# Rescheduling of the weight-split hand-offs between engines, gate and evacuation slots, the meta-token score matmul, and PSUM bank use around the first FFN-up iterations

A Trainium2 kernel in raw Bass, reviewed for correctness before it was run.

## The reference

~~~python
import math
import jax, jax.numpy as jnp
from jax import lax
import numpy as np
D_MODEL = 2048
BATCH = 1
SEQ = 256
DEPTH = 1
N_META = 16
D_MIX = D_MODEL
DA_HEADS = 8
DA_HEAD_DIM = 64
DA_WIDTH = DA_HEADS * 2 * DA_HEAD_DIM
GLA_HEADS = 4
GLA_WIDTH = D_MIX - DA_WIDTH
GLA_HEAD_V = GLA_WIDTH // GLA_HEADS
GLA_KEY_WIDTH = GLA_WIDTH // 2
GLA_HEAD_K = GLA_KEY_WIDTH // GLA_HEADS
GLA_GATE_RANK = 16
GLA_GATE_NORM = 16.0
GLA_CHUNK = 64
Q_BLOCK = 128
D_FF = 5632
CONV_W = 3
EPS = 1e-6
IN_SPLITS = (DA_WIDTH, DA_WIDTH, DA_WIDTH, GLA_KEY_WIDTH, GLA_KEY_WIDTH, GLA_WIDTH, GLA_WIDTH, GLA_GATE_RANK)
IN_COLS = sum(IN_SPLITS)
kernel_name = "hymba_diffattn_gla_convffn_trunk"
def rmsnorm(x, g):
    xf = x.astype(jnp.float32)
    y = xf * lax.rsqrt(jnp.mean(xf * xf, axis=-1, keepdims=True) + EPS) * g.astype(jnp.float32)
    return y.astype(x.dtype)
def split_cols(p):
    idx = np.cumsum(IN_SPLITS)[:-1].tolist()
    return jnp.split(p, idx, axis=-1)
def diff_attention(q, k, v, lam, subln_g, lam_init):
    dtype = q.dtype
    B, L, _ = q.shape
    Lp = -(-L // Q_BLOCK) * Q_BLOCK
    nb = Lp // Q_BLOCK
    pad = ((0, 0), (0, Lp - L), (0, 0))
    q = jnp.pad(q.astype(jnp.float32), pad).reshape(B, Lp, DA_HEADS, 2, DA_HEAD_DIM).transpose(0, 2, 3, 1, 4)
    k = jnp.pad(k.astype(jnp.float32), pad).reshape(B, Lp, DA_HEADS, 2, DA_HEAD_DIM).transpose(0, 2, 3, 1, 4)
    v = jnp.pad(v.astype(jnp.float32), pad).reshape(B, Lp, DA_HEADS, 2 * DA_HEAD_DIM).transpose(0, 2, 1, 3)
    q_blocks = q.reshape(B, DA_HEADS, 2, nb, Q_BLOCK, DA_HEAD_DIM).transpose(3, 0, 1, 2, 4, 5)
    kpos = jnp.arange(Lp)
    scale = DA_HEAD_DIM ** -0.5
    def block(args):
        qb, blk = args
        s = jnp.einsum('bhcqd,bhckd->bhcqk', qb, k) * scale
        qpos = blk * Q_BLOCK + jnp.arange(Q_BLOCK)
        mask = kpos[None, :] <= qpos[:, None]
        s = jnp.where(mask, s, -jnp.inf)
        p = jax.nn.softmax(s, axis=-1)
        p_diff = p[:, :, 0] - lam * p[:, :, 1]
        return jnp.einsum('bhqk,bhke->bhqe', p_diff, v)
    o = lax.map(block, (q_blocks, jnp.arange(nb)))
    o = o.transpose(1, 0, 3, 2, 4).reshape(B, Lp, DA_HEADS, 2 * DA_HEAD_DIM)[:, :L]
    o = rmsnorm(o, subln_g) * (1.0 - lam_init)
    return o.reshape(B, L, DA_WIDTH).astype(dtype)
def gla(q, k, v, g_out, gate_lr, w2, b2, norm_g):
    dtype = v.dtype
    B, L, _ = v.shape
    f32 = jnp.float32
    gk = jax.nn.log_sigmoid(gate_lr.astype(f32) @ w2.astype(f32) + b2.astype(f32)) / GLA_GATE_NORM
    P = GLA_CHUNK - N_META
    T = P + L
    N = T // GLA_CHUNK
    pad = ((0, 0), (P, 0), (0, 0))
    def chunks(t, hd):
        t = jnp.pad(t.astype(f32), pad).reshape(B, N, GLA_CHUNK, GLA_HEADS, hd)
        return t.transpose(0, 3, 1, 2, 4)
    qc = chunks(q, GLA_HEAD_K) * (GLA_HEAD_K ** -0.5)
    kc = chunks(k, GLA_HEAD_K)
    vc = chunks(v, GLA_HEAD_V)
    gc = chunks(gk, GLA_HEAD_K)
    b = jnp.cumsum(gc, axis=3)
    q_in = qc * jnp.exp(b)
    k_in = kc * jnp.exp(-b)
    A = jnp.einsum('bhnid,bhnjd->bhnij', q_in, k_in)
    tril = jnp.tril(jnp.ones((GLA_CHUNK, GLA_CHUNK), dtype=bool))
    A = jnp.where(tril, A, 0.0)
    o_intra = jnp.einsum('bhnij,bhnjv->bhniv', A, vc)
    b_last = b[:, :, :, -1:, :]
    chunk_kv = jnp.einsum('bhncd,bhncv->bhndv', kc * jnp.exp(b_last - b), vc)
    decay = jnp.exp(b_last[:, :, :, 0, :])
    def step(S, inp):
        dec, kv = inp
        return dec[..., None] * S + kv, S
    S0 = jnp.zeros((B, GLA_HEADS, GLA_HEAD_K, GLA_HEAD_V), f32)
    _, S_prev = lax.scan(step, S0, (jnp.moveaxis(decay, 2, 0), jnp.moveaxis(chunk_kv, 2, 0)))
    S_prev = jnp.moveaxis(S_prev, 0, 2)
    o_inter = jnp.einsum('bhncd,bhndv->bhncv', q_in, S_prev)
    o = (o_intra + o_inter).transpose(0, 2, 3, 1, 4).reshape(B, T, GLA_HEADS, GLA_HEAD_V)[:, P:]
    o = rmsnorm(o, norm_g).reshape(B, L, GLA_WIDTH)
    return (o * jax.nn.silu(g_out.astype(f32))).astype(dtype)
def conv_ffn(h, w_up, conv_w, conv_b, w_down):
    L = h.shape[1]
    u = h @ w_up
    up = jnp.pad(u, ((0, 0), (CONV_W - 1, 0), (0, 0)))
    uc = conv_b + sum(conv_w[i] * up[:, i:i + L] for i in range(CONV_W))
    a, val = jnp.split(uc, 2, axis=-1)
    return (jax.nn.silu(a) * val) @ w_down
def setup_inputs(seed: int = 0) -> dict:
    key = jax.random.key(seed)
    ks = jax.random.split(key, 20)
    f32 = jnp.float32
    def nrm(k, shape, scale):
        return jax.random.normal(k, shape, f32) * scale
    def gain(k, shape):
        return 1.0 + 0.05 * jax.random.normal(k, shape, f32)
    return {
        "x": nrm(ks[0], (BATCH, SEQ, D_MODEL), 1.0),
        "meta_tokens": nrm(ks[1], (N_META, D_MODEL), 1.0),
        "pre_mix_g": gain(ks[2], (DEPTH, D_MODEL)),
        "w_in": nrm(ks[3], (DEPTH, D_MODEL, IN_COLS), D_MODEL ** -0.5),
        "da_lambda": nrm(ks[4], (DEPTH, 4, DA_HEAD_DIM), 0.1),
        "da_subln_g": gain(ks[5], (DEPTH, 2 * DA_HEAD_DIM)),
        "gla_gate_w2": nrm(ks[6], (DEPTH, GLA_GATE_RANK, GLA_KEY_WIDTH), GLA_GATE_RANK ** -0.5),
        "gla_gate_b": nrm(ks[7], (DEPTH, GLA_KEY_WIDTH), 0.01),
        "gla_norm_g": gain(ks[8], (DEPTH, GLA_HEAD_V)),
        "w_out": nrm(ks[9], (DEPTH, D_MIX, D_MODEL), D_MIX ** -0.5),
        "post_mix_g": gain(ks[10], (DEPTH, D_MODEL)),
        "pre_ffn_g": gain(ks[11], (DEPTH, D_MODEL)),
        "w_up": nrm(ks[12], (DEPTH, D_MODEL, 2 * D_FF), D_MODEL ** -0.5),
        "conv_w": nrm(ks[13], (DEPTH, CONV_W, 2 * D_FF), CONV_W ** -0.5),
        "conv_b": nrm(ks[14], (DEPTH, 2 * D_FF), 0.01),
        "w_down": nrm(ks[15], (DEPTH, D_FF, D_MODEL), D_FF ** -0.5),
        "post_ffn_g": gain(ks[16], (DEPTH, D_MODEL)),
    }
def reference(x, meta_tokens, pre_mix_g, w_in, da_lambda, da_subln_g, gla_gate_w2, gla_gate_b,
              gla_norm_g, w_out, post_mix_g, pre_ffn_g, w_up, conv_w, conv_b, w_down, post_ffn_g):
    B = x.shape[0]
    meta = jnp.broadcast_to(meta_tokens.astype(x.dtype)[None], (B, N_META, D_MODEL))
    h_res = jnp.concatenate([meta, x], axis=1)
    for l in range(DEPTH):
        lam_init = 0.8 - 0.6 * math.exp(-0.3 * l)
        h = rmsnorm(h_res, pre_mix_g[l])
        q_da, k_da, v_da, q_g, k_g, v_g, g_g, lr_g = split_cols(h @ w_in[l])
        lamv = da_lambda[l].astype(jnp.float32)
        lam = jnp.exp(jnp.sum(lamv[0] * lamv[1])) - jnp.exp(jnp.sum(lamv[2] * lamv[3])) + lam_init
        o_da = diff_attention(q_da, k_da, v_da, lam, da_subln_g[l], lam_init)
        o_gla = gla(q_g, k_g, v_g, g_g, lr_g, gla_gate_w2[l], gla_gate_b[l], gla_norm_g[l])
        y = jnp.concatenate([o_da, o_gla], axis=-1) @ w_out[l]
        h_res = h_res + rmsnorm(y, post_mix_g[l])
        h = rmsnorm(h_res, pre_ffn_g[l])
        y = conv_ffn(h, w_up[l], conv_w[l], conv_b[l], w_down[l])
        h_res = h_res + rmsnorm(y, post_ffn_g[l])
    return h_res[:, N_META:]
_drawn_inputs = setup_inputs
def setup_inputs(seed=0):
    import zlib
    import numpy as np
    out = dict(_drawn_inputs(seed))
    spreads = {}
    factors = {'da_lambda': 133.296, 'gla_gate_b': 26.087, 'conv_b': 7.014}
    for name, (base, spread) in spreads.items():
        noise = np.random.default_rng([zlib.crc32(name.encode()), seed]).standard_normal(out[name].shape)
        drawn = base * np.exp(spread * noise) if base else spread * noise
        out[name] = __import__('jax').numpy.asarray(drawn.astype(out[name].dtype))
    for name, factor in factors.items():
        out[name] = (out[name] * factor).astype(out[name].dtype)
    return out
~~~

## The kernel before

This version passed the check below.

Parts that the change does not touch are left out, as marked.

~~~python
import math
from contextlib import ExitStack
import concourse.bass as bass
from concourse import mybir
ALU = mybir.AluOpType
ACT = mybir.ActivationFunctionType
AX = mybir.AxisListType
F32 = mybir.dt.float32
F32R = mybir.dt.float32r
BF16 = mybir.dt.bfloat16
P = 128
EPS = 1e-6
MASKED = -1e30
BIGGEST = 3e38
CHUNK = 1024
RAW = 8
SPLIT = 4
STREAM_LEAD = 4
SIDE = 4
BANK = 512
def lo_on_vector(j):
    return j % 2 == 0
# ... lines 23 to 47 left out
BANKS_OF = {"x_rms": 1, "lr": 1, "gates": 1, "scores": 3, "probs_T": 2,
            "attend": 1, "c_scores": 2, "c_T": 1, "c_attend": 1, "c_attend_rest": 0, "c_sums": 1, "m_sums": 1, "da_o_T": 1, "v_T": 2, "k_T": 2, "kv": 2, "gla_o": 2,
            "gla_o_T": 2}
C_BASE = 61
X_RMS_SLOT, LR_SLOT = 8, 9
FIRST_LO = 12
N_WARM = 12
SCAN_SLOTS = (14, 16, 20, 22)
M_SLOT = 92
# ... lines 57 to 60 left out
def trunk(nc, features, columns, lr_columns, w_in, da_lambda, gate_rows, w_out, w_up, w_down, post_ffn_g,
# ... lines 62 to 65 left out
    KT = d_model // P
    CONV_TAPS = 3
    Q0 = n_meta - (CONV_TAPS - 1)
    NQ = n_tok - Q0
# ... lines 70 to 80 left out
    NM = n_meta - Q0
    NF = d_ff // P
    N_A, N_S = n_meta + P, 2 * n_meta + 3 * P
# ... lines 84 to 93 left out
    T_Q, T_K, T_V = 0, n_da, 2 * n_da
    T_QG, T_KG, T_VG, T_GG = 24, 28, 32, 40
    N_PROJ = 48
# ... lines 97 to 106 left out
    N_UP = d_ff // 256
# ... lines 108 to 110 left out
    N_BEFORE_UP = 2 * len(pairs) + KT
    N_OUT = (OUT1 - IN1) // RAW
# ... lines 113 to 118 left out
    with ExitStack() as ctx:
        def sb(name, shape, dt=F32):
            return ctx.enter_context(nc.sbuf_tensor(name, shape, dt))
        def sem(name):
            return ctx.enter_context(nc.semaphore(name))
        psum = ctx.enter_context(nc.psum_tensor("psum", [P, 8, BANK], F32))
# ... lines 125 to 127 left out
        A_ROW = 288
# ... lines 129 to 141 left out
        NCONV = 2 * d_ff // P
        NPAR = 3 * KT + 4 + 2 + 1
# ... lines 144 to 176 left out
        TEMP = 6304
# ... lines 178 to 185 left out
        G_PRE, G_POST, G_FFN, G_GATEB, G_NORM, G_SUB = 0, KT, 2 * KT, 3 * KT, 3 * KT + 4, 3 * KT + 6
# ... lines 187 to 209 left out
        KV_AT = ((1, 0), (0, 0), (1, 1), (0, 1))
        def halos(t, col):
            return tile(t, 8).rearrange("p (h t) -> p h t", h=8)[:, :, col:col + NM]
        z_all = tile(32, 4).rearrange("p (h t) -> p h t", h=n_gla)
        az_all = tile(36, 4).rearrange("p (h t) -> p h t", h=n_gla)
        b_rel, e_pos, e_neg, e_dec, q_in, k_in, k_dec = (tile(T_V + n) for n in range(7))
        states = tile(T_K, 4)[:, 0:4 * dv].rearrange("p (c v) -> p c v", c=4)
        k_nat = tile(T_K + 4, 2)[:, 0:3 * P].rearrange("p (t k) -> p t k", t=3)
        a_T = tile(T_K + 6)
        vg_nat = carve(3 * dv).rearrange("p (t v) -> p t v", t=3)
        og = pv_buf[:, 0:2 * dv].rearrange("p (t v) -> p t v", t=2)
        sq_junk = carve(dv)
        assert used[0] == TEMP >= 3 * d_model
# ... lines 223 to 237 left out
        F_PIECES = [slice(n * BANK, m * BANK) for n, m in ((0, 2), (2, 4), (4, 5), (5, 6), (6, 7), (7, 8))]
# ... lines 239 to 270 left out
        y_squared = sem("y_squared")
        y_summed, y_half_made, eps_made = sem("y_summed"), sem("y_half_made"), sem("eps_made")
        y_sums_full, y_root_made, y_rstd_made, row_full = (
            sem(n) for n in ("y_sums_full", "y_root_made", "y_rstd_made", "row_full"))
        y_scaled, x1_ready = sem("y_scaled"), sem("x1_ready")
        nat_full, nat_free, nat_squared = sem("nat_full"), sem("nat_free"), sem("nat_squared")
        halo_summed, halo_full, x1_ms_ready, x1_root_made, x1_rstd_made, x1_row_full = (
            sem(n) for n in ("halo_summed", "halo_full", "x1_ms_ready", "x1_root_made", "x1_rstd_made", "x1_row_full"))
        tap_done, conv_step, conv_done, silu_done, act_made = (
            sem(n) for n in ("tap_done", "conv_step", "conv_done", "silu_done", "act_made"))
        d_hi_ready, d_ready = sem("d_hi_ready"), sem("d_ready")
        banks_done = sem("banks_done")
        f_ss_ready, f_ms_ready, f_rms_ready, f_recip, f_gained, f_scaled, f_done, f_done_p, stored = (
            sem(n) for n in ("f_ss_ready", "f_ms_ready", "f_rms_ready", "f_recip", "f_gained", "f_scaled",
                             "f_done", "f_done_p", "stored"))
        XT_PARTS = ((0, 2), (2, 4), (4, 8), (8, 12), (12, 16))
        PART_OF = {k0: n for n, (k0, _) in enumerate(XT_PARTS)}
        def lo_ready(j):
            return lo_ready_v if lo_on_vector(j) else lo_ready_p
        def load_chunk(sp, src, rev, j, first_round=False):
            if not first_round:
                sp.wait_ge(lo_ready(j), rev * 4 + (j // 2 - 3))
            dst = raw[:, j, :]
            if len(src.shape) == 3:
                dst = dst.rearrange("p (k n) -> p k n", k=4)
            sp.dma_start(dst, src).then_inc(raw_landed[j], 16)
        def split_hi(eng, rev, j, first=False):
            eng.wait_ge(raw_landed[j], rev * 16 + 16)
            if not first:
                eng.wait_ge(chunk_used, rev * RAW + (j - SPLIT + 1))
            eng.activation(w_hi[:, j % SPLIT, :], raw[:, j, :], ACT.Copy).then_inc(hi_ready, 1)
        def split_lo(eng, rev, j):
            eng.wait_ge(hi_ready, rev * RAW + (j + 1))
            eng.tensor_tensor(w_lo[:, j % SPLIT, :], raw[:, j, :], w_hi[:, j % SPLIT, :], ALU.subtract)\
               .then_inc(lo_ready(j), 1)
        def await_split(pe, rev, j):
            pe.wait_ge(lo_ready(j), rev * 4 + (j // 2 + 1))
        def project_chunk(pe, rev, j, bank, t0, t1, await_tile=None, k0=None):
            await_split(pe, rev, j)
            for kk in range(4):
# ... lines 311 to 313 left out
                for m in range(2):
                    cols = slice(kk * 2 * P + m * P, kk * 2 * P + (m + 1) * P)
                    for step, (w, a) in enumerate(((w_hi, a_hi), (w_lo, a_hi), (w_hi, a_lo))):
                        mm = pe.matmul(psum[:, bank + m, 0:t1 - t0], w[:, j % SPLIT, cols], a[:, k, t0:t1],
                                       start=(k == 0 and step == 0), stop=(k == KT - 1 and step == 2))
            mm.then_inc(chunk_used, 1)
        def turn(step, n=0):
            return first_turn[step] + n
# ... lines 322 to 334 left out
        GROUPS = ((0, P), (P, 2 * P), (NQ - P, NQ))
        SUMS = 260
# ... lines 337 to 350 left out
        META = slice(64, 64 + n_meta)
        TOKENS = ((0, n_meta), (n_meta, n_meta + P), (n_meta + P, n_tok))
        QUERIES = ((0, NM), (NM, NM + P), (NM + P, NQ))
        DA_Q = ((n_meta, n_meta + P, 0, N_A), (n_meta + P, n_tok, N_A, N_S))
# ... lines 355 to 402 left out
        def _(pool):
# ... lines 404 to 408 left out
            masked(ident[:], 0.0, [[-1, P]], 0, 1, ALU.not_equal, 1.0).then_inc(consts_made, 1)
            pool.memset(ones[:], 1.0).then_inc(consts_made, 1)
            pool.memset(tail_gained[:], 0.0).then_inc(consts_made, 1)
            masked(causal[:], 0.0, [[-1, P]], 0, 1, ALU.is_ge, MASKED).then_inc(consts_made, 1)
            pool.memset(eps[:], EPS).then_inc(eps_made, 1)
            link(pool.memset(scan_keep[:], 1.0))
            pool.memset(scan_keep[:, n_meta:n_tok].rearrange("p (c t) -> p c t", t=64)[:, :, 0:1], 0.0)\
                .then_inc(consts_made, 1)
            link(masked(block_T[:], 1.0, [[1, P]], 0, -1, ALU.is_ge, 0.0))
            pool.memset(block_T[0:64, 64:P], 0.0).then_inc(consts_made, 1)
            masked(c_mask[:], 0.0, [[-1, n_meta]], Q0, 1, ALU.is_ge, MASKED).then_inc(consts_made, 1)
            pool.memset(tile(T_VG - 1)[:, n_tok - META.start:n_tok], 0.0).then_inc(consts_made, 1)
            pool.wait_ge(lo_ready_p, FIRST_LO // 2)
            for slot in range(STREAM_LEAD, IN1):
                ahead = slot + STREAM_LEAD
                if ahead >= FIRST_LO and not lo_on_vector(ahead):
                    split_lo(pool, ahead // RAW, ahead % RAW)
                if slot == LR_SLOT:
                    pool.wait_ge(ss_summed, 1)
                    pool.memset(v_meta_rows, 0.0).then_inc(meta_zeroed, 1)
                    pool.memset(pT_meta_rows, 0.0).then_inc(meta_zeroed, 1)
                for hd in range(n_gla):
                    if slot == min(84 + 4 * hd, IN1 - 1):
                        pool.wait_ge(silu_ready, hd + 1)
                        for v in range(2):
                            await_evacuated(pool, ("gla_o_T", hd), v)
                            t = T_VG + 2 * hd + v
                            pool.tensor_tensor(tile(t)[:, NM:NQ], tile(t)[:, NM:NQ],
                                               tile(T_GG + 2 * hd + v)[:, n_meta:n_tok], ALU.mult).then_inc(gated, 1)
                        if hd >= n_gla - 2:
                            heads = slice(0, 2 * hd + 2) if hd == n_gla - 2 else slice(2 * hd, 2 * hd + 2)
                            pool.wait_ge(m_written, 1)
                            pool.tensor_tensor(halos(T_VG, 0)[:, heads], halos(T_VG, 0)[:, heads],
                                               halos(T_GG, Q0)[:, heads], ALU.mult).then_inc(gated, 1)
            with pool.Fori(0, (OUT1 - IN1) // RAW) as i:
                for j in range(RAW):
                    if not lo_on_vector(j):
                        split_lo(pool, i + (IN1 + j + STREAM_LEAD) // RAW, (j + STREAM_LEAD) % RAW)
            with pool.Fori(0, N_UP) as i:
                for j in range(RAW):
                    if not lo_on_vector(j):
# ... lines 450 to 457 left out
            for n in (1, 2):
                pool.wait_ge(f_scaled, n)
                cols = F_PIECES[n]
                pool.tensor_tensor(y_out[:, cols], y_out[:, cols], x1_flat[:, cols], ALU.add).then_inc(f_done_p, 1)
        @block.scalar
        def _(act_e):
# ... lines 464 to 470 left out
            def first_half_hi(half):
                act_e.wait_ge(raw_landed[0] if half else first_landed, 16)
                cols = slice(half * BANK, (half + 1) * BANK)
                act_e.activation(w_hi[:, 0, cols], raw[:, 0, cols], ACT.Copy).then_inc(hi_ready if half else first_hi, 1)
            for k in range(KT):
                if k in PART_OF:
# ... lines 477 to 484 left out
            def heads_hi(g):
                act_e.wait_ge(chunk_used, IN1 - 3 + g)
                for k in range(4 * g, 4 * g + 4):
                    if k < n_da:
                        await_evacuated(act_e, ("da_o_T", k))
                        act_e.wait_ge(c_written, 1)
                    else:
                        act_e.wait_ge(gated, 7 if k < KT - 2 else 10)
                    copy(a_hi[:, k, 0:NQ], heads_tile(k)).then_inc(a_hi_ready, 1)
            for slot in range(IN1):
# ... lines 495 to 503 left out
                         .then_inc(free(step), 1)
                if slot == LR_SLOT + 1:
                    act_e.preload_act_table_set("natural_log_exp_and_others")
                    act_e.wait_ge(lam_sums, 1)
                    act_e.activation(lam2[:], lam2[:], ACT.Exp).then_inc(lam_exps, 1)
                    act_e.wait_ge(par_ready, 1)
                    for hd in range(n_gla):
                        await_evacuated(act_e, ("gates", hd))
                    link(act_e.activation(az_all, z_all, ACT.Abs))
                    link(act_e.activation(az_all, az_all, ACT.Exp, scale=-1.0))
                if slot == LR_SLOT + 2:
                    act_e.activation(az_all, az_all, ACT.Ln, bias=1.0).then_inc(soft_ready, 1)
                for h in range(n_da):
                    lag = slot - da_base(h)
                    if lag == 7:
                        await_evacuated(act_e, ("attend", h))
                        for t in range(2):
# ... lines 521 to 565 left out
                for hd in range(n_gla):
                    lag = slot - gla_base(hd)
                    if lag == 0:
# ... lines 569 to 573 left out
                        for v in range(2):
                            await_full(act_e, step, v)
                            src = psum[:, bank_of(step, v), 0:3 * P].rearrange("p (t e) -> p t e", t=3)
                            copy(vg_nat[:, 1:3, v * P:(v + 1) * P], src[:, 1:3, :])
                            copy(vg_nat[64:P, 0, v * P:(v + 1) * P], src[64:P, 0, :]).then_inc(free(step, v), 1)
                    if lag == 3:
                        step = ("k_T", hd)
                        await_full(act_e, step, 0)
                        src = psum[:, bank_of(step), 0:3 * P].rearrange("p (t e) -> p t e", t=3)
                        copy(k_nat[:, 1:3, :], src[:, 1:3, :])
                        copy(k_nat[META, 0, :], src[META, 0, :]).then_inc(free(step), 1)
                    if lag == 7:
                        step = ("gla_o", hd)
                        await_full(act_e, step, 0)
                        src = psum[:, bank_of(step), :].rearrange("p (t v) -> p t v", t=2)
                        for t in range(2):
                            link(act_e.activation(sq_junk, src[:, t, :], ACT.Square, accum_out=og_ss[:, t:t + 1]))
                        copy(og, src).then_inc(free(step), 1)
                    if lag == 8:
                        act_e.wait_ge(og_ms_ready, hd + 1)
# ... lines 594 to 599 left out
                for hd in range(n_gla):
                    if slot == 83 + 4 * hd:
                        act_e.wait_ge(tiles_evacuated, 2 * (20 + hd) + 2)
                        g = tile(T_GG + 2 * hd, 2).rearrange("p (v t) -> p v t", v=2)[:, :, Q0:n_tok]
                        act_e.activation(g, g, ACT.Silu).then_inc(silu_ready, 1)
# ... lines 605 to 608 left out
            def out_half(i, half):
                for j in range(4 * half, 4 * half + 4):
                    if j % 4 == 3:
                        act_e.wait_ge(chunk_used, i * RAW + (IN1 + j + 1))
                        act_e.wait_ge(y_summed, i * 2 + (half + 2))
                        for n, m in enumerate((1, 0)):
                            if m == 0:
                                act_e.wait_ge(tiles_evacuated, i * 4 + (2 * len(pairs) + 2 * half + 1))
                            act_e.activation(y_sq[:, m, :], psum[:, 2 * half + m, 0:NQ], ACT.Square)\
                                 .then_inc(y_squared, 1)
# ... lines 619 to 627 left out
            act_e.activation(y_sq[:, 0, :], psum[:, 2, 0:NQ], ACT.Square).then_inc(y_squared, 1)
            act_e.wait_ge(chunk_used, OUT1)
            act_e.activation(y_sq[:, 1, :], psum[:, 3, 0:NQ], ACT.Square).then_inc(y_squared, 1)
            act_e.wait_ge(eps_made, 1)
            act_e.wait_ge(y_sums_full, 1)
            act_e.activation(y_root[:], psum[:, ROW_BANK, SUMS:SUMS + 3], ACT.Sqrt, scale=1.0 / d_model, bias=eps[:])\
                 .then_inc(y_root_made, 1)
            act_e.dma_start(g_row, post_ffn_g[0:1, :].to_broadcast([P, d_model])).then_inc(g_row_landed, 16)
            def up_hi(k):
                act_e.wait_ge(x1_ready, k + 1 if k < 2 else k // 2 + 2)
                act_e.activation(a_hi[:, k, 0:NQ], xT[:, k, Q0:n_tok], ACT.Copy, scale=par_col(G_FFN + k))\
                    .then_inc(a_hi_ready, 1)
            def natural(n):
                act_e.wait_ge(nat_full, n + 1)
                src = psum[:, nat_bank(n), :]
                act_e.activation(nat_junk[:, n * BANK:(n + 1) * BANK], src, ACT.Square, accum_out=x1_ss[:, n % 2, n // 2:n // 2 + 1])\
                    .then_inc(nat_squared, 1)
                copy(x1_nat[:, n % 2, (n // 2) * BANK:(n // 2 + 1) * BANK], src).then_inc(nat_free, 1)
            def split_ahead_up(i, j):
                split_hi(act_e, i + (OUT1 + j + STREAM_LEAD) // RAW, (j + STREAM_LEAD) % RAW)
            def conv_current(i, half, c_sb_new=False):
                for m in range(2):
                    t = 2 * half + m
                    act_e.wait_ge(tiles_evacuated, i * 4 + (N_BEFORE_UP + t + 1))
                    if not c_sb_new:
                        act_e.wait_ge(act_made, i * 2)
# ... lines 654 to 660 left out
            def up_iteration(i, last=False):
                for half in range(2):
                    for j in range(4 * half, 4 * half + 4):
                        split_ahead_up(i, j)
                        if last and j == 4:
                            act_e.wait_ge(chunk_used, UP1 - 3)
                            for kt in range(2):
                                down_hi(kt, kt)
                    conv_current(i, half)
            def down_hi(kt, slot):
                act_e.wait_ge(act_made, kt + 1)
                copy(d_hi[:, slot, :], act[:, bass.ds(kt * seq, seq)]).then_inc(d_hi_ready, 1)
            up_hi(0)
            up_hi(1)
            split_hi(act_e, OUT1 // RAW, 3)
            for k in range(2, 6):
                up_hi(k)
            split_ahead_up(0, 0)
            up_hi(6)
            up_hi(7)
            natural(0)
# ... lines 682 to 759 left out
        def _(dve):
# ... lines 761 to 768 left out
                x_lo(k)
            def heads_lo(g):
                for k in range(4 * g, 4 * g + 4):
                    dve.wait_ge(a_hi_ready, k + 1)
                    dve.tensor_tensor(a_lo[:, k, 0:NQ], heads_tile(k), a_hi[:, k, 0:NQ], ALU.subtract)\
                        .then_inc(a_ready, 1)
            for slot in range(IN1):
                ahead = slot + STREAM_LEAD
                if lo_on_vector(ahead) or ahead < FIRST_LO:
                    split_lo(dve, ahead // RAW, ahead % RAW)
                if 2 <= slot < 5:
                    dve.wait_ge(ss_ready, slot)
                    link(dve.tensor_tensor(x_sq_groups[:, 0], x_sq_groups[:, 0], x_sq_groups[:, slot - 1], ALU.add))
                if slot == 4:
                    link(dve.tensor_tensor(x_sq[:, 0:2], x_sq[:, 0:2], x_sq[:, 2:4], ALU.add))
# ... lines 784 to 795 left out
                    link(dve.tensor_tensor(lamb[:, :, 0, :], lamb[:, :, 0, :], lamb[:, :, 1, :], ALU.mult))
                    dve.tensor_reduce(lam2[:], lamb[:, :, 0, :], AX.X, ALU.add).then_inc(lam_sums, 1)
                if slot == LR_SLOT + 2:
                    dve.wait_ge(lam_exps, 1)
                    link(dve.tensor_tensor(neg_lam[:], lam2[:, 1:2], lam2[:, 0:1], ALU.subtract))
                    link(dve.tensor_scalar(neg_lam[:], neg_lam[:], lam_init, None, ALU.subtract))
                if slot == 5 or slot % 4 == 3 and slot > 3:
                    p = slot // 4 if slot % 4 == 3 else 0
                    _, t0, kind = pairs[p]
                    a = Q0 if kind == "q" else 0
                    dve.wait_ge(chunk_used, 4 * p + 4)
                    for m in range(2):
                        dst, src = tile(t0 + m)[:, a:n_tok], psum[:, 2 * (p % 2) + m, 0:n_tok - a]
                        if p < 2:
                            dve.tensor_copy(dst, src).then_inc(tiles_evacuated, 1)
                        else:
                            dve.tensor_tensor(dst, src, rb[:, a:n_tok], ALU.mult).then_inc(tiles_evacuated, 1)
                if slot == X_RMS_SLOT:
                    await_evacuated(dve, ("x_rms", 0))
                    link(dve.reciprocal(rb[:], rb[:]))
                if slot == LR_SLOT:
                    step = ("lr", 0)
                    await_full(dve, step)
                    dve.tensor_tensor(lrT[:], psum[:, bank_of(step), 0:n_tok], rb[:], ALU.mult).then_inc(free(step), 1)
                if slot == LR_SLOT + 1:
                    for hd in range(n_gla):
                        step = ("gates", hd)
                        await_full(dve, step)
                        dve.tensor_scalar(z_all[:, hd, :], psum[:, bank_of(step), 0:n_tok], par_col(G_GATEB + hd), None,
                                          ALU.add).then_inc(free(step), 1)
                if slot == LR_SLOT + 2:
                    dve.wait_ge(tiles_evacuated, 4)
                    for p in range(2):
                        _, t0, kind = pairs[p]
                        a = Q0 if kind == "q" else 0
                        for m in range(2):
                            dst = tile(t0 + m)[:, a:n_tok]
                            dve.tensor_tensor(dst, dst, rb[:, a:n_tok], ALU.mult).then_inc(first_scaled, 1)
                if slot == LR_SLOT + 3:
                    dve.wait_ge(soft_ready, 1)
                    link(dve.scalar_tensor_tensor(out=z_all, in0=z_all, scalar=0.0, in1=az_all, op0=ALU.min,
                                                  op1=ALU.subtract))
                if slot in SCAN_SLOTS:
                    hd = SCAN_SLOTS.index(slot)
                    dve.wait_ge(consts_made, 5)
# ... lines 841 to 1013 left out
            heads_lo(3)
            def split_ahead_out(i, half):
                for j in range(4 * half, 4 * half + 4):
                    if lo_on_vector(j):
                        split_lo(dve, i + (IN1 + j + STREAM_LEAD) // RAW, (j + STREAM_LEAD) % RAW)
            def evacuate_y(i, t):
                dve.tensor_scalar(proj[:, bass.ds(i * 4 * n_tok + (T_QG + t) * n_tok, NQ)], psum[:, t, 0:NQ],
                                  par[:, bass.ds(i * 4 + (G_POST + t), 1)], None, ALU.mult).then_inc(tiles_evacuated, 1)
            def out_half(i, half):
                split_ahead_out(i, half)
                dve.wait_ge(chunk_used, i * RAW + (IN1 + 4 * half + 4))
                evacuate_y(i, 2 * half)
                dve.wait_ge(y_squared, i * 4 + (2 * half + 1))
                evacuate_y(i, 2 * half + 1)
                dve.wait_ge(y_squared, i * 4 + (2 * half + 2))
                dve.wait_ge(y_summed, i * 2 + (half + 2))
                dve.tensor_tensor(y_acc, y_acc, y_sq, ALU.add).then_inc(y_summed, 1)
            with dve.Fori(0, N_OUT - 1) as i:
                out_half(i, 0)
                out_half(i, 1)
            out_half(N_OUT - 1, 0)
            split_ahead_out(N_OUT - 1, 1)
            dve.wait_ge(y_summed, 1 + KT // 2)
            link(dve.tensor_tensor(y_acc[:, 0, :], y_acc[:, 0, :], y_acc[:, 1, :], ALU.add))
            dve.wait_ge(y_squared, KT - 1)
            dve.tensor_tensor(y_acc[:, 0, :], y_acc[:, 0, :], y_sq[:, 0, :], ALU.add).then_inc(y_summed, 1)
            evacuate_y(N_OUT - 1, 2)
            dve.wait_ge(y_squared, KT)
# ... lines 1042 to 1053 left out
            def add_x(a, b, n):
# ... lines 1055 to 1057 left out
                dve.tensor_tensor(x1, x1, psum[:, bank:bank + b - a, 0:NQ], ALU.add).then_inc(x1_ready, 1)
            def split_ahead_up(i, j):
                if lo_on_vector(j):
                    split_lo(dve, i + (OUT1 + j + STREAM_LEAD) // RAW, (j + STREAM_LEAD) % RAW)
            dve.wait_ge(y_root_made, 1)
            dve.reciprocal(y_rstd[:], y_root[:]).then_inc(y_rstd_made, 1)
            dve.wait_ge(tiles_evacuated, N_BEFORE_UP)
            dve.wait_ge(row_full, 1)
            for k in range(2):
                scale_y(k, k + 1, k + 1)
                add_x(k, k + 1, k + 1)
            for g in range(1, KT // 2):
                scale_y(2 * g, 2 * g + 2, g + 2)
                up_lo(2 * g - 2)
                add_x(2 * g, 2 * g + 2, g + 2)
                up_lo(2 * g - 1)
                if g == 4:
                    split_ahead_up(0, 0)
                if g == 6:
                    split_ahead_up(0, 2)
            up_lo(KT - 2)
            up_lo(KT - 1)
            halo = xT[:, :, Q0:n_meta]
            link(dve.tensor_tensor(halo_sq[:], halo, halo, ALU.mult))
            dve.tensor_reduce(halo_ss[:], halo_sq[:].rearrange("p k t -> p t k"), AX.X, ALU.add).then_inc(halo_summed, 1)
            def evacuate_up(i, half, used, u_sb_new=False, bank=0):
                dve.wait_ge(chunk_used, i * RAW + (OUT1 + used))
                for m in range(2):
                    t = 2 * half + m
                    if not u_sb_new:
                        dve.wait_ge(conv_done, i * 4 + (t - 1))
                    dve.tensor_tensor(u_sb[:, m, :], psum[:, (bank or 2 * half) + m, 0:NQ], rb2[:], ALU.mult)\
                        .then_inc(tiles_evacuated, 1)
                for m in range(2):
                    t = 2 * half + m
                    w = i * 2 + (m + NF * half)
                    dve.wait_ge(tiles_evacuated, i * 4 + (N_BEFORE_UP + t + 1))
                    dve.wait_ge(tap_done, i * 4 + (t + 1))
                    dve.scalar_tensor_tensor(out=c_sb[:, t, :], in0=u_sb[:, m, 1:1 + seq], scalar=tap(1, w),
# ... lines 1097 to 1122 left out
            dve.tensor_reduce(x1_rstd[:, 0:2], x1_ss[:], AX.X, ALU.add).then_inc(x1_ms_ready, 1)
            split_ahead_up(1, 0)
            dve.wait_ge(x1_root_made, 1)
            dve.reciprocal(x1_rstd[0:NM, 2:3], x1_rstd[0:NM, 2:3])
            dve.reciprocal(x1_rstd[:, 0:2], x1_rstd[:, 0:2]).then_inc(x1_rstd_made, 1)
            dve.wait_ge(x1_row_full, 1)
            link(dve.tensor_copy(rb2[:], psum[:, NAT_BANK, 0:NQ]))
            evacuate_up(0, 0, RAW - 1, u_sb_new=True)
            evacuate_up(0, 1, RAW)
            gate_up(0)
            split_ahead_up(1, 2)
            evacuate_up(1, 0, 4, bank=Y2_BANK)
            split_ahead_up(1, 4)
            split_ahead_up(1, 6)
            evacuate_up(1, 1, 8)
            gate_up(1)
            with dve.Fori(2, N_UP - 1) as i:
                up_iteration(i)
            up_iteration(N_UP - 1, last=True)
            dve.wait_ge(act_made, 2 * N_UP)
            with dve.Fori(0, (DOWN1 - UP1) // RAW - 1) as i:
# ... lines 1144 to 1187 left out
        def _(pe):
# ... lines 1189 to 1193 left out
            def gla_transposes(bank, t):
                return transposes(bank, [(0, proj[:, t * n_tok - 64:t * n_tok + 64])] +
                                  [(n * P, tile(t)[:, TOKENS[n][0]:TOKENS[n][1]]) for n in (1, 2)])
            def busy(bank, n):
                for _ in range(n):
                    pe.matmul(psum[:, bank, 0:P], ones[:], ident[:], start=True, stop=True)
# ... lines 1200 to 1303 left out
            def v_T(step):
                hd = step[1]
                pe.wait_ge(tiles_evacuated, 2 * (14 + hd + 2 * (hd // 2)) + 2)
                if hd == 0:
                    pe.wait_ge(consts_made, 8)
# ... lines 1309 to 1311 left out
            def k_T(step):
                hd = step[1]
                pe.wait_ge(qk_ready, hd + 1)
                await_free(pe, step, 0)
                gla_transposes(bank_of(step), T_V + 6).then_inc(full(step), 1)
                await_free(pe, step, 1)
                bank = bank_of(step, 1)
                pe.matmul(psum[META, bank, 2 * P:2 * P + NM], k_in[:, 0:n_meta], q_in[:, Q0:n_meta], start=True, stop=True)
                for r, (a, b) in enumerate(TOKENS[1:]):
                    mm = pe.matmul(psum[:, bank, r * P:(r + 1) * P], k_in[:, a:b], q_in[:, a:b], start=True, stop=True)
                mm.then_inc(full(step, 1), 1)
            def kv(step):
                hd = step[1]
                await_evacuated(pe, ("v_T", hd), 0)
# ... lines 1326 to 1369 left out
            busy(3, N_WARM)
            def early_chunk(j, bank, t0):
                for step, (w, a) in enumerate(((w_hi, a_hi), (w_lo, a_hi), (w_hi, a_lo))):
                    if step == 1:
                        await_split(pe, 0, j)
                    for kk in range(4):
# ... lines 1376 to 1384 left out
                        for m in range(2):
                            cols = slice(kk * 2 * P + m * P, kk * 2 * P + (m + 1) * P)
                            mm = pe.matmul(psum[:, bank + m, 0:n_tok - t0], w[:, j % SPLIT, cols], a[:, k, t0:n_tok],
                                           start=(k == 0 and step == 0), stop=(k == KT - 1 and step == 2))
                mm.then_inc(chunk_used, 1)
            for slot in range(IN1):
                p, kind = slot // 4, pairs[slot // 4][2]
                t0 = Q0 if kind == "q" else 0
                if slot % 4 == 0 and p >= 2:
                    pe.wait_ge(tiles_evacuated, 2 * (p - 1))
                if slot < 6:
                    early_chunk(slot, 2 * p, t0)
# ... lines 1397 to 1400 left out
            def out_chunk(i, j):
                half = j // 4
                if j % 4 == 0:
                    pe.wait_ge(tiles_evacuated, i * 4 + (2 * len(pairs) + 2 * half - 2))
                    pe.wait_ge(y_summed, i * 2 + (half + 1))
                project_chunk(pe, i + IN1 // RAW, j, 2 * half, 0, NQ, lambda k: pe.wait_ge(a_ready, k + 1))
            with pe.Fori(0, N_OUT - 1) as i:
                for j in range(RAW):
# ... lines 1409 to 1411 left out
            def product(bank, j, kk, m, k, ncol):
# ... lines 1413 to 1416 left out
                return mm
            await_split(pe, OUT1 // RAW - 1, RAW - 1)
            for m in range(2):
                for kk in range(4):
                    mm = product(2 + m, RAW - 1, kk, m, KT - 4 + kk, NQ)
                mm.then_inc(y_half_made if m == 0 else chunk_used, 1)
            for b in range(SIDE):
                pe.wait_ge(side_free[b], (turns - b + SIDE - 1) // SIDE)
            def token_sums(n, squares):
                for c, (a, b) in enumerate(GROUPS):
                    mm = pe.matmul(psum[:, ROW_BANK, SUMS + c:SUMS + c + 1], squares[:, a:b], ones[:, 0:1],
                                   start=(n == 0 and c == 0), stop=(n == 1 and c == 2))
                return mm
            pe.wait_ge(y_summed, 2 + KT // 2)
            token_sums(0, y_acc[:, 0, :])
            busy(Y2_BANK, 2)
            pe.wait_ge(y_squared, KT)
            token_sums(1, y_sq[:, 1, :]).then_inc(y_sums_full, 1)
            busy(Y2_BANK, 3)
            pe.wait_ge(y_rstd_made, 1)
            spread(ROW_BANK, slice(2 * P, NQ), y_rstd[:, 2:3])
            for c in range(2):
                mm = spread(ROW_BANK, slice(c * P, (c + 1) * P), y_rstd[:, c:c + 1])
            mm.then_inc(row_full, 1)
            busy(NAT_BANK, 6)
            def up_chunk(i, j, bank=0):
                if j % 4 == 0:
                    pe.wait_ge(tiles_evacuated, i * 4 + (N_BEFORE_UP + 2 * (j // 4) - 2))
                project_chunk(pe, i + OUT1 // RAW, j, bank or 2 * (j // 4), 0, NQ)
            def natural(n):
                if n not in (0, 7):
                    pe.wait_ge(nat_free, n)
                t0 = n_meta + (n % 2) * P
                transposes(nat_bank(n), [(kk * P, xT[:, 4 * (n // 2) + kk, t0:t0 + P]) for kk in range(4)])\
                    .then_inc(nat_full, 1)
            pe.wait_ge(tiles_evacuated, N_BEFORE_UP)
            for j in range(2):
                await_split(pe, OUT1 // RAW, j)
            for kk in range(4):
                pe.wait_ge(a_hi_ready, KT + kk + 1)
                for step, (w, a) in enumerate(((w_hi, a_hi), (w_lo, a_hi), (w_hi, a_lo))):
                    if step == 2:
                        pe.wait_ge(a_ready, KT + kk + 1)
                    for j in range(2):
# ... lines 1461 to 1464 left out
                        if kk == 3 and step == 2:
                            mm.then_inc(chunk_used, 1)
            natural(0)
            for j in range(2, RAW):
                project_chunk(pe, OUT1 // RAW, j, 2 * (j % 2), 0, NQ,
                              None if j % 2 else lambda k: pe.wait_ge(a_ready, KT + k + 1), k0=4 * (j // 2))
                natural(j - 1)
            natural(7)
            pe.wait_ge(nat_free, 7)
            pe.wait_ge(halo_summed, 1)
            for j in range(RAW):
                if j < 4:
                    project_chunk(pe, OUT1 // RAW + 1, j, Y2_BANK, 0, NQ)
                else:
                    up_chunk(1, j)
                if j == 0:
                    pe.matmul(psum[0:NM, NAT_BANK, SUMS:SUMS + 1], halo_ss[:], ones[:, 0:1], start=True, stop=True)\
                        .then_inc(halo_full, 1)
                if j == 1:
                    pe.wait_ge(x1_rstd_made, 1)
                    spread(NAT_BANK, slice(0, NM), x1_rstd[0:NM, 2:3])
# ... lines 1486 to 1491 left out
            def down_chunk(i, j, first=False):
                await_split(pe, i + UP1 // RAW, j)
                pe.wait_ge(d_ready, i * 4 + (j // 2 + 1))
                for t in range(2):
                    for n in range(2):
                        bank = 4 * t + 2 * (j % 2) + n
                        for s, (a, w) in enumerate(((d_hi, w_hi), (d_lo, w_hi), (d_hi, w_lo))):
                            mm = pe.matmul(psum[:, bank, :], a[:, j // 2, t * P:(t + 1) * P],
                                           w[:, j % SPLIT, n * BANK:(n + 1) * BANK],
                                           start=(first and s == 0), stop=False)
                mm.then_inc(chunk_used, 1)
            pe.wait_ge(tiles_evacuated, N_BEFORE_UP + 2 * NF - 2)
            for b in range(SIDE):
                pe.wait_ge(side_free[b], (turns - b + SIDE - 1) // SIDE)
            for j in range(RAW):
                if j == 1:
                    pe.wait_ge(tiles_evacuated, N_BEFORE_UP + 2 * NF)
                down_chunk(0, j, first=(j < 2))
            N_DOWN = (DOWN1 - UP1) // RAW
# ... lines 1511 to 1528 left out
def kernel(**inputs):
# ... lines 1530 to 1554 left out
    for name, a in laid.items():
        a = np.ascontiguousarray(a)
        arrays[f"in_{name}"] = a
        args.append(nc.dram_tensor(f"in_{name}", a.shape, mybir.dt.from_np(a.dtype), kind="ExternalInput").ap())
    shape = tuple(given["x"].shape)
    out = nc.dram_tensor("out_0", shape, F32, kind="ExternalOutput").ap()
# ... lines 1561 to 1564 left out
~~~

## The change

The change removes stalls at the phase boundaries of the fused trunk. The vector engine takes over the odd low-half splits for the first chunks of the output projection, so that Pool's gating work at the end of the input projection no longer holds them back. The first evacuation, the first scaling by the row norm and some ahead-of-time splits move earlier, and the gate nonlinearity moves one slot later. The second half of FFN-up iteration 1 accumulates in `ROW_BANK` and its neighbour, so TensorE need not wait for iteration 0's banks. The small meta-token score matmul becomes a full 128-column matmul over a wide slice.

~~~diff
--- before.py
+++ after.py
@@ -212,8 +212,9 @@
             return tile(t, 8).rearrange("p (h t) -> p h t", h=8)[:, :, col:col + NM]
         z_all = tile(32, 4).rearrange("p (h t) -> p h t", h=n_gla)
         az_all = tile(36, 4).rearrange("p (h t) -> p h t", h=n_gla)
         b_rel, e_pos, e_neg, e_dec, q_in, k_in, k_dec = (tile(T_V + n) for n in range(7))
+        k_in_wide = proj[:, (T_V + 5) * n_tok - 64:(T_V + 5) * n_tok + 64]
         states = tile(T_K, 4)[:, 0:4 * dv].rearrange("p (c v) -> p c v", c=4)
         k_nat = tile(T_K + 4, 2)[:, 0:3 * P].rearrange("p (t k) -> p t k", t=3)
         a_T = tile(T_K + 6)
         vg_nat = carve(3 * dv).rearrange("p (t v) -> p t v", t=3)
@@ -273,8 +274,9 @@
         y_sums_full, y_root_made, y_rstd_made, row_full = (
             sem(n) for n in ("y_sums_full", "y_root_made", "y_rstd_made", "row_full"))
         y_scaled, x1_ready = sem("y_scaled"), sem("x1_ready")
         nat_full, nat_free, nat_squared = sem("nat_full"), sem("nat_free"), sem("nat_squared")
+        row_copied = sem("row_copied")
         halo_summed, halo_full, x1_ms_ready, x1_root_made, x1_rstd_made, x1_row_full = (
             sem(n) for n in ("halo_summed", "halo_full", "x1_ms_ready", "x1_root_made", "x1_rstd_made", "x1_row_full"))
         tap_done, conv_step, conv_done, silu_done, act_made = (
             sem(n) for n in ("tap_done", "conv_step", "conv_done", "silu_done", "act_made"))
@@ -420,9 +422,9 @@
             pool.memset(tile(T_VG - 1)[:, n_tok - META.start:n_tok], 0.0).then_inc(consts_made, 1)
             pool.wait_ge(lo_ready_p, FIRST_LO // 2)
             for slot in range(STREAM_LEAD, IN1):
                 ahead = slot + STREAM_LEAD
-                if ahead >= FIRST_LO and not lo_on_vector(ahead):
+                if FIRST_LO <= ahead < IN1 and not lo_on_vector(ahead):
                     split_lo(pool, ahead // RAW, ahead % RAW)
                 if slot == LR_SLOT:
                     pool.wait_ge(ss_summed, 1)
                     pool.memset(v_meta_rows, 0.0).then_inc(meta_zeroed, 1)
@@ -439,8 +441,9 @@
                             heads = slice(0, 2 * hd + 2) if hd == n_gla - 2 else slice(2 * hd, 2 * hd + 2)
                             pool.wait_ge(m_written, 1)
                             pool.tensor_tensor(halos(T_VG, 0)[:, heads], halos(T_VG, 0)[:, heads],
                                                halos(T_GG, Q0)[:, heads], ALU.mult).then_inc(gated, 1)
+            pool.wait_ge(lo_ready_p, (IN1 + STREAM_LEAD) // 2)
             with pool.Fori(0, (OUT1 - IN1) // RAW) as i:
                 for j in range(RAW):
                     if not lo_on_vector(j):
                         split_lo(pool, i + (IN1 + j + STREAM_LEAD) // RAW, (j + STREAM_LEAD) % RAW)
@@ -506,13 +509,14 @@
                     act_e.preload_act_table_set("natural_log_exp_and_others")
                     act_e.wait_ge(lam_sums, 1)
                     act_e.activation(lam2[:], lam2[:], ACT.Exp).then_inc(lam_exps, 1)
                     act_e.wait_ge(par_ready, 1)
+                if slot == LR_SLOT + 2:
                     for hd in range(n_gla):
                         await_evacuated(act_e, ("gates", hd))
                     link(act_e.activation(az_all, z_all, ACT.Abs))
                     link(act_e.activation(az_all, az_all, ACT.Exp, scale=-1.0))
-                if slot == LR_SLOT + 2:
+                if slot == LR_SLOT + 3:
                     act_e.activation(az_all, az_all, ACT.Ln, bias=1.0).then_inc(soft_ready, 1)
                 for h in range(n_da):
                     lag = slot - da_base(h)
                     if lag == 7:
@@ -631,8 +635,9 @@
             act_e.wait_ge(eps_made, 1)
             act_e.wait_ge(y_sums_full, 1)
             act_e.activation(y_root[:], psum[:, ROW_BANK, SUMS:SUMS + 3], ACT.Sqrt, scale=1.0 / d_model, bias=eps[:])\
                  .then_inc(y_root_made, 1)
+            split_hi(act_e, OUT1 // RAW, 3)
             act_e.dma_start(g_row, post_ffn_g[0:1, :].to_broadcast([P, d_model])).then_inc(g_row_landed, 16)
             def up_hi(k):
                 act_e.wait_ge(x1_ready, k + 1 if k < 2 else k // 2 + 2)
                 act_e.activation(a_hi[:, k, 0:NQ], xT[:, k, Q0:n_tok], ACT.Copy, scale=par_col(G_FFN + k))\
@@ -671,9 +676,8 @@
                 act_e.wait_ge(act_made, kt + 1)
                 copy(d_hi[:, slot, :], act[:, bass.ds(kt * seq, seq)]).then_inc(d_hi_ready, 1)
             up_hi(0)
             up_hi(1)
-            split_hi(act_e, OUT1 // RAW, 3)
             for k in range(2, 6):
                 up_hi(k)
             split_ahead_up(0, 0)
             up_hi(6)
@@ -771,11 +775,23 @@
                 for k in range(4 * g, 4 * g + 4):
                     dve.wait_ge(a_hi_ready, k + 1)
                     dve.tensor_tensor(a_lo[:, k, 0:NQ], heads_tile(k), a_hi[:, k, 0:NQ], ALU.subtract)\
                         .then_inc(a_ready, 1)
+            def evacuate_pair(p, used):
+                _, t0, kind = pairs[p]
+                a = Q0 if kind == "q" else 0
+                dve.wait_ge(chunk_used, used)
+                for m in range(2):
+                    dst, src = tile(t0 + m)[:, a:n_tok], psum[:, 2 * (p % 2) + m, 0:n_tok - a]
+                    if p < 2:
+                        dve.tensor_copy(dst, src).then_inc(tiles_evacuated, 1)
+                    else:
+                        dve.tensor_tensor(dst, src, rb[:, a:n_tok], ALU.mult).then_inc(tiles_evacuated, 1)
             for slot in range(IN1):
                 ahead = slot + STREAM_LEAD
-                if lo_on_vector(ahead) or ahead < FIRST_LO:
+                if slot == 4:
+                    evacuate_pair(0, 4)
+                if lo_on_vector(ahead) or ahead < FIRST_LO or ahead >= IN1:
                     split_lo(dve, ahead // RAW, ahead % RAW)
                 if 2 <= slot < 5:
                     dve.wait_ge(ss_ready, slot)
                     link(dve.tensor_tensor(x_sq_groups[:, 0], x_sq_groups[:, 0], x_sq_groups[:, slot - 1], ALU.add))
@@ -798,19 +814,10 @@
                 if slot == LR_SLOT + 2:
                     dve.wait_ge(lam_exps, 1)
                     link(dve.tensor_tensor(neg_lam[:], lam2[:, 1:2], lam2[:, 0:1], ALU.subtract))
                     link(dve.tensor_scalar(neg_lam[:], neg_lam[:], lam_init, None, ALU.subtract))
-                if slot == 5 or slot % 4 == 3 and slot > 3:
-                    p = slot // 4 if slot % 4 == 3 else 0
-                    _, t0, kind = pairs[p]
-                    a = Q0 if kind == "q" else 0
-                    dve.wait_ge(chunk_used, 4 * p + 4)
-                    for m in range(2):
-                        dst, src = tile(t0 + m)[:, a:n_tok], psum[:, 2 * (p % 2) + m, 0:n_tok - a]
-                        if p < 2:
-                            dve.tensor_copy(dst, src).then_inc(tiles_evacuated, 1)
-                        else:
-                            dve.tensor_tensor(dst, src, rb[:, a:n_tok], ALU.mult).then_inc(tiles_evacuated, 1)
+                if slot % 4 == 3 and slot > 3:
+                    evacuate_pair(slot // 4, slot + 1)
                 if slot == X_RMS_SLOT:
                     await_evacuated(dve, ("x_rms", 0))
                     link(dve.reciprocal(rb[:], rb[:]))
                 if slot == LR_SLOT:
@@ -822,17 +829,17 @@
                         step = ("gates", hd)
                         await_full(dve, step)
                         dve.tensor_scalar(z_all[:, hd, :], psum[:, bank_of(step), 0:n_tok], par_col(G_GATEB + hd), None,
                                           ALU.add).then_inc(free(step), 1)
-                if slot == LR_SLOT + 2:
+                if slot == LR_SLOT:
                     dve.wait_ge(tiles_evacuated, 4)
                     for p in range(2):
                         _, t0, kind = pairs[p]
                         a = Q0 if kind == "q" else 0
                         for m in range(2):
                             dst = tile(t0 + m)[:, a:n_tok]
                             dve.tensor_tensor(dst, dst, rb[:, a:n_tok], ALU.mult).then_inc(first_scaled, 1)
-                if slot == LR_SLOT + 3:
+                if slot == LR_SLOT + 4:
                     dve.wait_ge(soft_ready, 1)
                     link(dve.scalar_tensor_tensor(out=z_all, in0=z_all, scalar=0.0, in1=az_all, op0=ALU.min,
                                                   op1=ALU.subtract))
                 if slot in SCAN_SLOTS:
@@ -1031,9 +1038,9 @@
             with dve.Fori(0, N_OUT - 1) as i:
                 out_half(i, 0)
                 out_half(i, 1)
             out_half(N_OUT - 1, 0)
-            split_ahead_out(N_OUT - 1, 1)
+            split_lo(dve, OUT1 // RAW, 0)
             dve.wait_ge(y_summed, 1 + KT // 2)
             link(dve.tensor_tensor(y_acc[:, 0, :], y_acc[:, 0, :], y_acc[:, 1, :], ALU.add))
             dve.wait_ge(y_squared, KT - 1)
             dve.tensor_tensor(y_acc[:, 0, :], y_acc[:, 0, :], y_sq[:, 0, :], ALU.add).then_inc(y_summed, 1)
@@ -1070,8 +1077,10 @@
                 scale_y(2 * g, 2 * g + 2, g + 2)
                 up_lo(2 * g - 2)
                 add_x(2 * g, 2 * g + 2, g + 2)
                 up_lo(2 * g - 1)
+                if g == 2:
+                    split_lo(dve, OUT1 // RAW, 2)
                 if g == 4:
                     split_ahead_up(0, 0)
                 if g == 6:
                     split_ahead_up(0, 2)
@@ -1125,17 +1134,18 @@
             dve.wait_ge(x1_root_made, 1)
             dve.reciprocal(x1_rstd[0:NM, 2:3], x1_rstd[0:NM, 2:3])
             dve.reciprocal(x1_rstd[:, 0:2], x1_rstd[:, 0:2]).then_inc(x1_rstd_made, 1)
             dve.wait_ge(x1_row_full, 1)
-            link(dve.tensor_copy(rb2[:], psum[:, NAT_BANK, 0:NQ]))
+            dve.tensor_copy(rb2[:], psum[:, NAT_BANK, 0:NQ]).then_inc(row_copied, 1)
+            dve.wait_ge(row_copied, 1)
             evacuate_up(0, 0, RAW - 1, u_sb_new=True)
+            split_ahead_up(1, 2)
             evacuate_up(0, 1, RAW)
             gate_up(0)
-            split_ahead_up(1, 2)
+            split_ahead_up(1, 4)
             evacuate_up(1, 0, 4, bank=Y2_BANK)
-            split_ahead_up(1, 4)
             split_ahead_up(1, 6)
-            evacuate_up(1, 1, 8)
+            evacuate_up(1, 1, 8, bank=ROW_BANK)
             gate_up(1)
             with dve.Fori(2, N_UP - 1) as i:
                 up_iteration(i)
             up_iteration(N_UP - 1, last=True)
@@ -1315,9 +1325,9 @@
                 await_free(pe, step, 0)
                 gla_transposes(bank_of(step), T_V + 6).then_inc(full(step), 1)
                 await_free(pe, step, 1)
                 bank = bank_of(step, 1)
-                pe.matmul(psum[META, bank, 2 * P:2 * P + NM], k_in[:, 0:n_meta], q_in[:, Q0:n_meta], start=True, stop=True)
+                pe.matmul(psum[:, bank, 2 * P:2 * P + NM], k_in_wide, q_in[:, Q0:n_meta], start=True, stop=True)
                 for r, (a, b) in enumerate(TOKENS[1:]):
                     mm = pe.matmul(psum[:, bank, r * P:(r + 1) * P], k_in[:, a:b], q_in[:, a:b], start=True, stop=True)
                 mm.then_inc(full(step, 1), 1)
             def kv(step):
@@ -1428,12 +1438,11 @@
                                    start=(n == 0 and c == 0), stop=(n == 1 and c == 2))
                 return mm
             pe.wait_ge(y_summed, 2 + KT // 2)
             token_sums(0, y_acc[:, 0, :])
-            busy(Y2_BANK, 2)
             pe.wait_ge(y_squared, KT)
             token_sums(1, y_sq[:, 1, :]).then_inc(y_sums_full, 1)
-            busy(Y2_BANK, 3)
+            busy(Y2_BANK, 2)
             pe.wait_ge(y_rstd_made, 1)
             spread(ROW_BANK, slice(2 * P, NQ), y_rstd[:, 2:3])
             for c in range(2):
                 mm = spread(ROW_BANK, slice(c * P, (c + 1) * P), y_rstd[:, c:c + 1])
@@ -1475,9 +1484,12 @@
             for j in range(RAW):
                 if j < 4:
                     project_chunk(pe, OUT1 // RAW + 1, j, Y2_BANK, 0, NQ)
                 else:
-                    up_chunk(1, j)
+                    if j == 4:
+                        pe.wait_ge(nat_free, 8)
+                        pe.wait_ge(row_copied, 1)
+                    project_chunk(pe, OUT1 // RAW + 1, j, ROW_BANK, 0, NQ)
                 if j == 0:
                     pe.matmul(psum[0:NM, NAT_BANK, SUMS:SUMS + 1], halo_ss[:], ones[:, 0:1], start=True, stop=True)\
                         .then_inc(halo_full, 1)
                 if j == 1:
~~~

## The check

The check is the build for the chip, then a run in the instruction-level simulator with its race detector on. The run must end, and the outputs must be finite and agree with the reference within bounds. The ways it can end:

A. it passes
B. a data race: two accesses to the same memory (SBUF, PSUM or DRAM) that nothing orders, a PSUM bank conflict among them
C. a semaphore race: a wait that different increments can meet, or an increment or clear that is not ordered with a wait and can change what the wait sees
D. deadlock or hang: instructions wait on each other for ever, whether the build finds the cycle, the simulator stops, or the run times out
E. NaN or inf turns up in an output or on the way
F. wrong values: finite, but they differ from the reference by more than the check allows
G. a read of memory that was never written or still holds another tile's data, or an access out of bounds
H. the build refuses the kernel: no space, an operand or instruction that the hardware rules do not allow, or a check of the builder such as low-precision accumulation
I. the chip stops the program with an error

## The review, before the run

Sizes used: `n_tok` 272, `RAW` 8, `SPLIT` 4, `STREAM_LEAD` 4. `N_PROJ` 48 gives 24 pairs of four chunks, so IN1 = 96 and OUT1 = 128.

**Split hand-off on `lo_ready_p` (least trusted).**
- Odd chunks signal `lo_ready_p`. Pool now handles only `FIRST_LO <= ahead < IN1`, so its last chunk in the slot loop is 95, at slot 91. Vector takes 97 and 99 through `or ahead >= IN1`, and still increments `lo_ready_p`.
- Totals match. Chunks 0 to 99 hold 50 odd ones, and `pool.wait_ge(lo_ready_p, (IN1 + STREAM_LEAD) // 2)` waits for 50 before Pool's chunk 101. Vector to Pool is therefore ordered.
- For Pool to Vector, the shown code has no matching wait. Chunk 95 is rev 11, j 7, so TensorE's `await_split` waits for 44 + 3 + 1 = 48.
- The intended 48th increment is Pool's for 95. Vector's increment for 97 should be the 49th.
- Before chunk 97, `split_lo` on Vector waits only for `hi_ready` >= 98. ScalarE's `split_hi` for 97 waits for its own raw DMA and for `chunk_used` >= 96 + (1 - 4 + 1) = 94. That means chunk 93 was used, which implies Pool's 47th increment, not its 48th.
- SP's load of 97 waits for `lo_ready_p` >= 45, which is chunk 89.
- Pool's later `gated` signals do not help. The `gated` >= 7 wait sits in `heads_hi(2)`, behind `chunk_used` >= 95, after the split of 97 would normally be issued.
- So Pool's 95 and Vector's 97 are unordered, and either can raise the count from 47 to 48.
- TensorE's wait for chunk 95 could then pass on 97's increment while Pool is still writing `w_lo` slot 3. SP's load of chunk 103 also waits for 48, and could overwrite `raw` slot 7 early.
- Normal timing probably hides this, but the order is not established. The earlier hand-off had `pool.wait_ge(lo_ready_p, FIRST_LO // 2)` for this purpose.

**Wide score matmul.** `k_in_wide` covers the last 64 columns of `q_in` and the first 64 of `k_in`, so output rows 64 to 79 still hold the meta keys. Both tiles are complete at `qk_ready`. The extra rows land in a bank this step already owns through `await_free(pe, step, 1)`. Nothing accumulates across these matmuls. Safe.

**FFN-up banks.** The waits `nat_free` >= 8 and `row_copied` >= 1 fit `natural(7)` in `ROW_BANK` and the row in `NAT_BANK`, provided the two are adjacent. That definition is not shown. `row_copied` needs `x1_row_full`, which the shown part begins to produce at j == 1, before j == 4. `evacuate_up(1, 1, 8, bank=ROW_BANK)` reads the same banks. Iteration 2 returns to banks 0 to 3 after evacuation counts that cover iteration 0.

**Vector order in iterations 0 and 1.** The split of `(1, 2)` now precedes `evacuate_up(0, 1)`, and `(1, 4)` precedes `evacuate_up(1, 0)`. If ScalarE issued `conv_current(0, 1)` before `split_hi` for `(1, 2)`, or `conv_current(1, 0)` before `(1, 4)`, the two engines would block each other. That ScalarE section is left out, so this stays a secondary doubt.

**OUT to UP boundary.** Chunks 128 and 130 are still split in order before 132. `split_hi` of 131 needs `chunk_used` 128, already awaited. TensorE needs chunk 130 only at j = 2, after Vector's g == 2 work. Safe.

**Gates and scaling.** Vector writes `z_all` at slot 10, ScalarE uses it at 11 and works on `az_all` at 12, Vector finishes at 13, and the scan starts at 14. `rb` is ready at slot 8, before the scaling at 9, and four evacuations are done by slot 7. `evacuate_pair(0, 4)` at slot 4 waits for four chunks whose splits are already issued. Safe, assuming its destination does not alias `x_sq`.

**Warm-up matmuls.** Fewer `busy` calls change no data.

**Numerics, dtypes, space.** No arithmetic on live values changes. One semaphore is added.

Chances: A 0.24, B 0.06, C 0.53, D 0.11, E 0.01, F 0.01, G 0.02, H 0.02, I 0.00.

Forecast: C

## The result

The version failed with a semaphore race.

~~~text
SemaphoreRace: DVE (I-2641) increments semaphore 122:lo_ready_p from 48 to 49 and is not ordered after SP (I-7965)'s wait for it >= 48, which can be met by Pool (I-609) (incremented it to 48) and also by this update: on hardware the wait may pass after either.
~~~

## The repair

A later version passed the same check. Against the failing version:

~~~diff
--- before.py
+++ after.py
@@ -784,18 +784,20 @@
                     dst, src = tile(t0 + m)[:, a:n_tok], psum[:, 2 * (p % 2) + m, 0:n_tok - a]
                     if p < 2:
                         dve.tensor_copy(dst, src).then_inc(tiles_evacuated, 1)
                     else:
                         dve.tensor_tensor(dst, src, rb[:, a:n_tok], ALU.mult).then_inc(tiles_evacuated, 1)
             for slot in range(IN1):
                 ahead = slot + STREAM_LEAD
                 if slot == 4:
                     evacuate_pair(0, 4)
+                if ahead == IN1:
+                    dve.wait_ge(lo_ready_p, IN1 // 2)
                 if lo_on_vector(ahead) or ahead < FIRST_LO or ahead >= IN1:
                     split_lo(dve, ahead // RAW, ahead % RAW)
                 if 2 <= slot < 5:
                     dve.wait_ge(ss_ready, slot)
                     link(dve.tensor_tensor(x_sq_groups[:, 0], x_sq_groups[:, 0], x_sq_groups[:, slot - 1], ALU.add))
                 if slot == 4:
                     link(dve.tensor_tensor(x_sq[:, 0:2], x_sq[:, 0:2], x_sq[:, 2:4], ALU.add))
                     dve.tensor_tensor(x_sq[:, 0], x_sq[:, 0], x_sq[:, 1], ALU.add).then_inc(ss_summed, 1)
                 if slot == LR_SLOT - 2:
~~~

## Why

**Fault.** The change gives `lo_ready_p` a second hand-over of its incrementing engine and leaves it unordered. These lines cause it:

- On Pool: `if FIRST_LO <= ahead < IN1 and not lo_on_vector(ahead):`
- On the vector engine: `if lo_on_vector(ahead) or ahead < FIRST_LO or ahead >= IN1:`

`lo_ready_p` counts odd chunks, and there are four turns:

- The vector engine makes the odd chunks below `FIRST_LO` = 12 (the splits of 1 and 3 are in lines left out).
- Pool makes 13 to 95.
- With this change, the vector engine makes 97 and 99.
- Pool resumes at 101.

The first change of hands is guarded by `pool.wait_ge(lo_ready_p, FIRST_LO // 2)`. The return to Pool is guarded by the new `pool.wait_ge(lo_ready_p, (IN1 + STREAM_LEAD) // 2)`, a wait for 50. Nothing guards the middle one.

**Arithmetic.** Odd chunks 1 to 95 number 48, so Pool's split of 95 (its slot 91) makes the 48th increment. The vector engine's split of 97 (its slot 93) makes the 49th.

The SP wait in the message is `sp.wait_ge(lo_ready(j), rev * 4 + (j // 2 - 3))`. For odd `j` it equals 48 only at `rev` 12, `j` 7, which is the load of chunk 103. That load reuses `raw` slot 7, which chunk 95 held. The wait is meant to say that Pool has finished reading that slot.

In the code shown, the wait directly before the vector engine's split of 97 is the one in `split_lo`, for `hi_ready` >= 98. ScalarE's `split_hi` of 97 needs `chunk_used` >= 94, so chunk 93 has been consumed. TensorE's wait for chunk 93 asks for 44 + 2 + 1 = 47. That chain proves Pool's 47th increment, not its 48th.

In the simulated run Pool came first, "Pool (I-609) (incremented it to 48)". The vector engine then moved the count from 48 to 49. With the two in the other order, the vector engine's increment would have met SP's wait. The tool says that on hardware the wait may pass after either.

The version before did not have this fault. From chunk 13 on, every odd split in the lines shown was Pool's, so program order kept the counts apart.

**Repair.** Only two lines were added: `if ahead == IN1:` and `dve.wait_ge(lo_ready_p, IN1 // 2)`. At slot 92, before chunks 96 and 97, the vector engine waits for 48.

Its increment for 97 therefore follows Pool's for 95, and only Pool can bring the count to 48. This cures the order itself and does more than quiet the tool, since a count of 48 again means that chunk 95 is split.

The wait can be met. Pool's split of 95 stands at its slot 91, before its gating at slot 92, and the repaired version ran to its end.

The repair touches nothing else. The wide score matmul, the use of `ROW_BANK`, the `row_copied` semaphore, the moved evacuations and the reordered splits all stay as they were in the version that passed. None of them caused this failure.

**Not settled.** The tool names one wait. By count, TensorE's `await_split` for chunk 95 also asks for 11 * 4 + 4 = 48 and had the same ambiguity, but no message shows it. How often the order would invert in practice is not shown. Placing the wait just before chunk 97 should also do (not run).

## On a chip

It could do harm on a chip, because only timing keeps Pool's split of chunk 95 ahead of the vector engine's split of 97. If the vector engine came first, SP could load chunk 103 over `raw` slot 7 while Pool still reads it, and TensorE could read `w_lo` slot 3 too early, giving wrong values with no error raised. This rests on the counts in the code and on the Trainium skill's overview page, which says the engines run independently and synchronise only through semaphores; no chip run is shown.

## The review in hindsight

The review was right in letter and in place. The deciding step was to trace what the vector engine's split of 97 actually waits for. `hi_ready` >= 98 leads to `chunk_used` >= 94, then to chunk 93, and so to "Pool's 47th increment, not its 48th". It did not stop at the matching totals of 50, which alone would have looked safe.

It named both waits for 48, TensorE's for chunk 95 and SP's for chunk 103. The tool reported the SP one, which the review mentioned second.

Its secondary doubt, a deadlock from the reordered splits in FFN-up iterations 0 and 1, came to nothing. The repaired version keeps that order and passed.

## What to carry to other kernels

When the work behind a counting semaphore passes from one engine to another, check every change of hands separately, including the one back. Where a wait asks for the count that the old incrementer's last increment is meant to reach, the new incrementer's first increment must be ordered after that last one, for example by a wait for that count. Equal totals do not show this: list each wait value, and ask whether any increment other than the intended one can reach it. A chain through other semaphores counts only if it proves the last increment, not the one before it.
